# A change to a kernel

A Trainium2 kernel in Tile. Each change is traced through the code before it is run; then its result is given, and at the end why.

## The inputs

From the reference program:

~~~python
D_MODEL = 1024
BATCH = 1
SEQ = 512
DEPTH = 1
HEAD_DIM = 64
Q_BLOCK = 128
A_HEADS = 4
A_PATTERNS = ((128, 1), (512, 4), (2048, 16))
A_GROUPS = 3
A_WIDTH = A_HEADS * HEAD_DIM
B_HEADS = 4
B_WIDTH = B_HEADS * HEAD_DIM
IDX_HEADS = 4
IDX_DIM = 64
TOPK_MAX = 256
C_HEADS = 4
C_WIDTH = C_HEADS * HEAD_DIM
C_LORA_W = 32
C_LORA_A = 32
C_LORA_G = 64
C_LORA_V = 16
C_IN = 3 * C_WIDTH + C_LORA_W + C_LORA_A + C_LORA_G
C_GN_EPS = 64e-5
D_HEADS = 4
D_INNER = D_HEADS * HEAD_DIM
D_GROUPS = 2
D_STATE = 64
D_CONV = 4
D_CHUNK = 128
D_XBC = D_INNER + 2 * D_GROUPS * D_STATE
D_NORM_EPS = 1e-5
N_BRANCH = 4
BRANCH_WIDTH = 256
N_EXPERT_GROUPS = 4
EXPERTS_PER_GROUP = 8
N_EXPERTS = N_EXPERT_GROUPS * EXPERTS_PER_GROUP
TOP_K_EXPERTS = 2
D_EXPERT = 512
MOE_BLOCK = 128
LN_EPS = 1e-5
DEEPNORM_ALPHA = (2 * DEPTH) ** 0.25
DEEPNORM_BETA = (8 * DEPTH) ** -0.25
IN_WIDTH = sum(size for _, size in IN_SEGMENTS)
kernel_name = 'hybrid_gated_dilated_dsa_rwkv7_ssd_hiermoe'
~~~

The reference program's inputs, by name, type and shape:

~~~text
x: float32 [1, 512, 1024]
w_in: float32 [1, 1024, 9160]
c_mu: float32 [1, 896]
c_w0: float32 [1, 256]
c_w2: float32 [1, 32, 256]
c_a0: float32 [1, 256]
c_a2: float32 [1, 32, 256]
c_g2: float32 [1, 64, 256]
c_kk: float32 [1, 256]
c_ka: float32 [1, 256]
c_rk: float32 [1, 4, 64]
c_gn_w: float32 [1, 256]
c_gn_b: float32 [1, 256]
c_v0: float32 [0, 256]
c_v1: float32 [0, 256, 16]
c_v2: float32 [0, 16, 256]
d_conv_w: float32 [1, 4, 512]
d_conv_b: float32 [1, 512]
d_dt_bias: float32 [1, 4]
d_a_log: float32 [1, 4]
d_skip: float32 [1, 4]
d_norm_w: float32 [1, 256]
w_branch: float32 [1, 4, 256, 1024]
w_out: float32 [1, 1024, 1024]
ln1_g: float32 [1, 1024]
ln1_b: float32 [1, 1024]
r_group: float32 [1, 1024, 4]
r_group_b: float32 [1, 4]
r_expert: float32 [1, 1024, 32]
r_expert_b: float32 [1, 32]
e_gate: float32 [1, 32, 1024, 512]
e_up: float32 [1, 32, 1024, 512]
e_down: float32 [1, 32, 512, 1024]
ln2_g: float32 [1, 1024]
ln2_b: float32 [1, 1024]
~~~

## The kernel

This version passes the check below. Parts that the changes do not touch are left out, as marked.

~~~python
import math
from contextlib import ExitStack, nullcontext
import concourse.bass as bass
import concourse.tile as tile
from concourse import mybir
F32 = mybir.dt.float32
F32R = mybir.dt.float32r
BF16 = mybir.dt.bfloat16
I32 = mybir.dt.int32
U32 = mybir.dt.uint32
AF = mybir.ActivationFunctionType
OP = mybir.AluOpType
AX = mybir.AxisListType
PSUM = bass.MemoryType.PSUM
P = 128
T = 512
DM = 1024
# ... lines 18 to 30 left out
def setup_consts(K, tmp):
    nc, tc = K.nc, K.tc
    c = K.const
    K.zero = c.tile([P, 1], F32, name="zero")
# ... lines 35 to 39 left out
    K.eps = c.tile([P, 1], F32, name="eps")
    nc.gpsimd.memset(K.eps, LN_EPS)
    K.diff = K.wst.tile([P, P], F32, name="diff")
    nc.vector.tensor_copy(K.diff, it)
    K.ident = c.tile([P, P], F32, name="ident")
    nc.vector.tensor_scalar(K.ident, K.diff, 0.0, None, op0=OP.is_equal)
    K.tri = K.wst.tile([P, P], F32, name="tri")
    nc.vector.tensor_scalar(K.tri, K.diff, 0.0, None, op0=OP.is_ge)
def load_params(K, prm, tmp):
# ... lines 49 to 52 left out
    K.off = {}
    o = 0
    for i, (name, r) in enumerate(PARAM_ROWS):
        K.off[name] = o
# ... lines 57 to 60 left out
    nc.tensor.transpose(ps, raw, K.ident)
    K.col = tmp.tile([P, P], F32, name="pcol")
    nc.vector.tensor_copy(K.col, ps)
    K.half = tmp.tile([P, P], F32, name="phalf")
    nc.vector.tensor_scalar(K.half, ps, 0.5, None, op0=OP.mult)
# ... lines 66 to 68 left out
    K.pc = pc
    K.omu = tmp.tile([P, 7], F32, name="omu")
    nc.vector.tensor_scalar(K.omu, K.col[:, K.off["mu"]:K.off["mu"] + 7], -1.0, 1.0, op0=OP.mult, op1=OP.add)
    yield
def c_consts(K, sb):
    nc = K.nc
    V = nc.vector
    K.bd1 = sb.tile([P, P], F32, name="bd1")
# ... lines 77 to 79 left out
    K.bdm = sb.tile([P, P], F32, name="bdm")
    V.tensor_scalar(K.bdm, K.bd1, 1.0 / 64, None, op0=OP.mult)
    K.hs = sb.tile([P, 2], F32, name="hs")
    V.memset(K.hs, 0.0)
    V.memset(K.hs[0:64, 0:1], 1.0)
    V.memset(K.hs[64:128, 1:2], 1.0)
    K.mA = sb.tile([P, 2, P], F32, name="mA")
    V.tensor_scalar(K.mA[:, 0, :], K.diff, 0.0, None, op0=OP.is_gt)
    V.tensor_scalar(K.mA[:, 1, :], K.diff, 0.0, None, op0=OP.is_ge)
    V.tensor_tensor(K.mA, K.mA, K.bd1[:, None, :].to_broadcast([P, 2, P]), op=OP.mult)
    K.one = sb.tile([P, P], F32, name="one")
    V.memset(K.one, 1.0)
    K.rst = sb.tile([P, HT], F32, name="rst")
    nc.gpsimd.memset(K.rst, 1.0)
    nc.gpsimd.memset(K.rst.rearrange("p (c s) -> p c s", s=CCH)[:, :, 0:1], 0.0)
    with K.tc.tile_pool(name="ctmp", bufs=1, side="right", reuse_waits="tile") as tp:
# ... lines 96 to 107 left out
        K.lm = sb.tile([P, 2, P], F32, name="lm")
# ... lines 109 to 113 left out
        K.m16 = sb.tile([P, 8], F32, name="m16")
# ... lines 115 to 117 left out
    V = K.nc.vector
    i = pool.tile(list(x.shape), I32, name=name + "i")
    t = pool.tile(list(x.shape), F32, name=name + "t")
    V.tensor_scalar(i, x.bitcast(I32), 1, None, op0=OP.logical_shift_right)
# ... lines 122 to 125 left out
        V.tensor_tensor(t, y, y, op=OP.mult)
        V.tensor_tensor(t, t, x, op=OP.mult)
        V.scalar_tensor_tensor(y, t, 1.5, y, op0=OP.add, op1=OP.mult)
    return y
def head_scale(K, w, PB, nr):
    nc = K.nc
    nrb = w()
    nc.scalar.copy(nrb.rearrange("p (b h s) -> p (b h) s", h=2, s=64),
                   nr.rearrange("p b h -> p (b h)").unsqueeze(2).to_broadcast([P, 4, 64]))
    pn2 = PB()
    for b in range(2):
        nc.tensor.matmul(pn2[:, b * P:(b + 1) * P], nrb[:, b * P:(b + 1) * P], K.ident, start=True, stop=True)
    return pn2
def inverse16(K, AB, X, Y):
    nc = K.nc
    V, G = nc.vector, nc.gpsimd
    wk = K.cwk
    m = K.m16[:, :, None].to_broadcast([P, 8, 16])
# ... lines 144 to 158 left out
    for t in range(1, 16):
        tt = tmp.rearrange("p a b -> p (a b)")[:, 0:t * t].rearrange("p (j s) -> p j s", s=t)
        V.tensor_tensor(tt, xy[:, 0, 0:t, 0:t].rearrange("p s j -> p j s"),
                        bk[:, 0:t, t].unsqueeze(1).to_broadcast([32, t, t]), op=OP.mult)
# ... lines 163 to 169 left out
    for j, dst in enumerate((X, Y)):
        for u in range(4):
            G.tensor_tensor(dst[:, u, :].rearrange("p (b s) -> p b s", s=16),
                            xc[:, j, u].unsqueeze(1).to_broadcast([P, 8, 16]), m, op=OP.mult)
def branch_c(K, ct, hf, z, r, k, v, wl, state, emit):
    nc, tc = K.nc, K.tc
    V, G, A, TE = nc.vector, nc.gpsimd, nc.scalar, nc.tensor
# ... lines 177 to 182 left out
    PB = lambda: ps1.tile([P, HT], F32, name="c1")
# ... lines 184 to 189 left out
    A.activation(lw, pw, AF.Tanh, scale=0.5, bias=K.pc("w0", ct, half=True))
    V.tensor_scalar(lw, lw, C1, C1, op0=OP.mult, op1=OP.add)
# ... lines 192 to 194 left out
    A.activation(a, pa, AF.Tanh, scale=0.5, bias=K.pc("a0", ct, half=True))
    L = w()
    V.tensor_tensor_scan(L, K.rst, lw, 0.0, op0=OP.mult, op1=OP.add)
    lx = lw
    G.tensor_tensor(lx, L, lw, op=OP.subtract)
    A.activation(lx, lx, AF.Exp)
    pi = w()
    A.activation(pi, L, AF.Exp, scale=-1.0)
# ... lines 203 to 210 left out
    for b in range(2):
        TE.matmul(pn[:, b, :], sq[:, b * P:(b + 1) * P], K.hs, start=True, stop=True)
# ... lines 213 to 218 left out
    V.scalar_tensor_tensor(km, km, 1.0, k, op0=OP.add, op1=OP.mult)
# ... lines 220 to 222 left out
    TE.matmul(pbn, K.bd1, rkm, start=True, stop=True)
    bon = wk.tile([P, HT], F32, name="bon", bufs=2)
    V.tensor_tensor(bon, v, pbn, op=OP.mult)
# ... lines 226 to 231 left out
    V.scalar_tensor_tensor(bt, a, 1.0, kk, op0=OP.add, op1=OP.mult)
    G.tensor_tensor(bt, bt, pi, op=OP.mult)
    kt = km
    V.tensor_tensor(kt, km, pi, op=OP.mult)
    mA = K.mA.rearrange("p a t -> p (a t)")[:, None, :].to_broadcast([P, 2, 2 * P])
    AB, AK = [], []
    for src, dst, nm in ((bt, AB, "AB"), (kt, AK, "AK")):
# ... lines 239 to 241 left out
        end = prod(0, 0)
        for h, b in ((1, 0), (0, 1), (1, 1)):
            with tc.issue_after(end.ins):
                end = prod(h, b)
        for h in range(2):
            m_ = wk.tile([P, 2, 2, P], F32, name=f"{nm}{h}", bufs=K.cu_bufs)
            V.tensor_tensor(m_.rearrange("p b a t -> p b (a t)"), ps[h], mA, op=OP.mult)
            dst.append(m_)
    RW = wk.tile([P, 2, 2, 2, 64], F32, name="RW", bufs=K.cu_bufs)
    nat = wk.tile([P, 2, 3, P], F32, name="nat", bufs=K.cu_bufs)
    for b in range(2):
        bs_ = slice(b * P, b * P + P)
        pt = P4()
        for j, src in enumerate((ar[:, b, 0, :], bt[:, bs_], kt[:, bs_], v[:, bs_])):
            TE.transpose(pt[:, j, :], src, K.ident)
        A.copy(RW[:, b, :, 0, :], pt[:, 0, :].rearrange("p (h j) -> p h j", h=2))
        A.copy(nat[:, b], pt[:, 1:4, :])
    PB = lambda: ps2.tile([P, HT], F32, name="c2")
# ... lines 260 to 265 left out
    for lv in range(2):
        ps = P4()
        for u, (h, b) in enumerate(hb):
            TE.matmul(ps[:, u, :], AB[h][:, b, 0, :], X[:, u, :], start=True, stop=True)
        V.tensor_tensor(U, ps, K.lm[:, lv, None, :].to_broadcast([P, 4, P]), op=OP.mult)
# ... lines 271 to 275 left out
        pv = P4()
        for u in range(4):
            TE.matmul(pv[:, u, :], U[:, u, :], Y[:, u, :], start=True, stop=True)
        V.tensor_tensor(Y, Y, pv, op=OP.add)
# ... lines 280 to 285 left out
    for u, (h, b) in enumerate(hb):
# ... lines 287 to 354 left out
    pg = PB()
    TE.matmul(pg, wl[64:128, ct, :], z[64:128], start=True, stop=True)
    g = w()
    A.copy(g, pg)
# ... lines 359 to 361 left out
    TE.matmul(pm, K.bdm, y, start=True, stop=True)
    V.tensor_tensor(y, y, pm, op=OP.subtract)
# ... lines 364 to 366 left out
    for b in range(2):
        TE.matmul(pn[:, b, :], sq[:, b * P:(b + 1) * P], K.hs, start=True, stop=True)
# ... lines 369 to 371 left out
    V.tensor_tensor(y, y, pn2, op=OP.mult)
# ... lines 373 to 376 left out
def branch_d(K, xb, z, dt4, prm, emit):
    nc, tc = K.nc, K.tc
    V, G, A, TE = nc.vector, nc.gpsimd, nc.scalar, nc.tensor
    psb = K.psb
    with ExitStack() as st:
# ... lines 382 to 384 left out
        for i, n in enumerate(("dtb", "alog", "skip")):
            nc.scalar.dma_start(out=rows[:, i, :], in_=prm[n].rearrange("(o h) -> o h", o=1).to_broadcast([P, 4]))
# ... lines 387 to 389 left out
        V.tensor_tensor(v, dt4, rows[:, 0:1, :].to_broadcast([P, 4, 4]), op=OP.add)
# ... lines 391 to 394 left out
        V.tensor_scalar(u, e, 1.0, None, op0=OP.add)
# ... lines 396 to 399 left out
        V.tensor_scalar(mz, u, 0.0, None, op0=OP.is_equal)
        V.tensor_tensor(u, u, mz, op=OP.add)
        V.reciprocal(u, u)
        V.tensor_tensor(l, l, u, op=OP.mult)
        V.tensor_tensor(l, l, mz, op=OP.add)
        V.tensor_tensor(l, l, e, op=OP.mult)
        dt = sb.tile([P, 4, 4], F32, name="dt")
        V.scalar_tensor_tensor(dt, v, 0.0, l, op0=OP.max, op1=OP.add)
        da = sb.tile([P, 4, 4], F32, name="da")
        V.scalar_tensor_tensor(da, dt, -1.0, nea[:, None, :].to_broadcast([P, 4, 4]), op0=OP.mult, op1=OP.mult)
# ... lines 410 to 420 left out
        A.activation(yn, z, AF.Tanh, scale=0.5)
        V.scalar_tensor_tensor(z, yn, 1.0, z, op0=OP.add, op1=OP.mult)
# ... lines 423 to 427 left out
        for i, m in enumerate((K.tri, K.one)):
# ... lines 429 to 433 left out
        V.tensor_tensor(ecs[:, 1], pcc[:, 1], cc, op=OP.subtract)
# ... lines 435 to 437 left out
        for c in range(NB):
            cs = slice(c * P, c * P + P)
            pt = psb.tile([P, 3, P], F32, name="pb")
            for i in range(3):
                TE.transpose(pt[:, i, :], xc[:, i, cs], K.ident)
# ... lines 443 to 447 left out
            G.tensor_tensor(xd, hv(xs), dt[:, c, :].unsqueeze(2).to_broadcast([P, 4, 64]), op=OP.mult)
            pr = psb.tile([P, 4, P], F32, name="pb")
            for h in range(4):
                TE.matmul(pr[:, h, :], da[:, c, h:h + 1].to_broadcast([P, P]), K.tri, start=True, stop=True)
            cr = wk.tile([P, 4, P], F32, name="dcr", bufs=1)
            A.copy(cr, pr)
            dec = wk.tile([P, 4, P], F32, name="ddg")
            for h in range(4):
                V.tensor_scalar(dec[:, h, :], cr[:, h, :], cc[:, c, h:h + 1], 0.0, op0=OP.subtract, op1=OP.min)
            A.activation(dec, dec, AF.Exp)
            ec = ecs[:, :, c, :]
            pg = psb.tile([P, 4, P], F32, name="pb")
            pg1 = psb.tile([P, 4, P], F32, name="pb")
            for g, t_ in ((0, pg), (1, pg1)):
# ... lines 462 to 464 left out
            V.tensor_tensor(gm[:, 0], pg[:, 0], K.tri, op=OP.mult)
            V.tensor_tensor(gm[:, 1], pg1[:, 0], K.tri, op=OP.mult)
            for g in range(2):
                V.tensor_tensor(dec[:, 2 * g:2 * g + 2], dec[:, 2 * g:2 * g + 2],
                                gm[:, g:g + 1, :].to_broadcast([P, 2, P]), op=OP.mult)
# ... lines 470 to 473 left out
            G.tensor_tensor(y, hv(xs), rows[:, 2, :].unsqueeze(2).to_broadcast([P, 4, 64]), op=OP.mult)
            V.tensor_tensor(y, y, py, op=OP.add)
            if c > 0:
# ... lines 477 to 479 left out
                V.tensor_tensor(yo, po, ec[:, 0, :].unsqueeze(2).to_broadcast([P, 4, 64]), op=OP.mult)
                V.tensor_tensor(y, y, yo, op=OP.add)
            if c < NB - 1:
                G.tensor_tensor(xd, xd, ec[:, 1, :].unsqueeze(2).to_broadcast([P, 4, 64]), op=OP.mult)
# ... lines 484 to 500 left out
        V.tensor_tensor(yg, yg, ss.rearrange("p b g -> p (b g)").unsqueeze(2).to_broadcast([P, 8, P]), op=OP.mult)
        for ct in range(2):
            pt = psb.tile([P, T], F32, name="pb")
            for c in range(NB):
                TE.transpose(pt[:, c * P:c * P + P], yn[:, c, ct * P:ct * P + P], K.ident)
# ... lines 506 to 508 left out
def branch_b(K, st, q, k, v, iq, ik, iw, emit):
    nc, tc = K.nc, K.tc
    V, G, A, TE = nc.vector, nc.gpsimd, nc.scalar, nc.tensor
    psb = K.psb
    MARK, OUT = -3.4e38, -3.0e38
# ... lines 514 to 516 left out
    V.tensor_scalar(cau, K.diff, 0.0, OUT, op0=OP.is_gt, op1=OP.mult)
    cau2 = sb.tile([P, P], F32, name="cau2")
    V.tensor_scalar(cau2, K.diff, 0.0, NEG, op0=OP.is_gt, op1=OP.mult)
    bias = [cau2, None, None, None]
    for i in range(1, NB):
        n = P * (i + 1)
        qs = slice(i * P, i * P + P)
        acc = wk.tile([P, T], F32, name="acc", bufs=1)
        for h in range(4):
# ... lines 526 to 530 left out
            if h == 0:
                V.tensor_scalar(acc[:, :n], r[:, :n], iw[:, i, h:h + 1], 0.0, op0=OP.mult, op1=OP.add)
            else:
                V.scalar_tensor_tensor(acc[:, :n], r[:, :n], iw[:, i, h:h + 1], acc[:, :n],
                                       op0=OP.mult, op1=OP.add)
        G.tensor_tensor(acc[:, n - P:n], acc[:, n - P:n], cau, op=OP.add)
        w2 = wk.tile([P, T], F32, name="wk2", bufs=1)
        src, dst = acc, w2
# ... lines 539 to 547 left out
    for i in range(NB):
# ... lines 549 to 554 left out
        for h in range(4):
# ... lines 556 to 564 left out
            for j in range(i + 1):
                TE.transpose(pt[:, j * P:j * P + P], s[:, j * P:j * P + P], K.ident)
# ... lines 567 to 573 left out
        V.tensor_tensor(o, po, ls.unsqueeze(2).to_broadcast([P, 4, 64]), op=OP.mult)
        pt = psb.tile([P, 2, P], F32, name="pb")
        for ct in range(2):
            TE.transpose(pt[:, ct, :], o[:, 2 * ct:2 * ct + 2, :].rearrange("p h q -> p (h q)"), K.ident)
# ... lines 578 to 582 left out
    V = nc.vector
# ... lines 584 to 608 left out
def branch_a(K, st, q, k, v1, v2, v3, emit):
    nc, tc = K.nc, K.tc
    V, G, A, TE = nc.vector, nc.gpsimd, nc.scalar, nc.tensor
# ... lines 612 to 616 left out
    for i in range(NB):
# ... lines 618 to 629 left out
        for h in range(4):
# ... lines 631 to 647 left out
            for j in range(nj):
                TE.transpose(pt[:, j, :], s[:, j * P:j * P + P], K.ident)
            TE.transpose(pt[0:nk, 2, :], s[:, o2:o2 + nk], K.ident)
            TE.transpose(pt[0:nk, 3, :], s[:, o3:o3 + nk], K.ident)
# ... lines 652 to 662 left out
        V.reciprocal(ls, ls)
        o = wk.tile([P, 4, 64], F32, name="ao")
        V.tensor_tensor(o, po, ls.unsqueeze(2).to_broadcast([P, 4, 64]), op=OP.mult)
        pt = psb.tile([P, 2, P], F32, name="pb")
        for ct in range(2):
            TE.transpose(pt[:, ct, :], o[:, 2 * ct:2 * ct + 2, :].rearrange("p h q -> p (h q)"), K.ident)
            A.copy(oT[ct][:, i * P:i * P + P].rearrange("p (w r) -> p r w", r=4),
                   pt[:, ct, :].rearrange("p (r w) -> p r w", r=4))
    for ct in range(2):
        emit(ct, oT[ct])
NE = 32
DE = 512
CAP = 64
NS = 4
ND = NE - NS
TILES = (((14, 32), (15, 32), (16, 32), (17, 32)), ((2, 64), (3, 64)), ((4, 64), (5, 64)), ((0, 96), (27, 32)),
         ((6, 64), (7, 64)), ((8, 64), (9, 64)), ((18, 32), (19, 32), (20, 32), (21, 32)), ((1, 96), (26, 32)),
         ((10, 64), (11, 64)), ((22, 32), (23, 32), (24, 32), (25, 32)), ((12, 64), (13, 64)))
RESIDUAL = (2, 6)
NL = 8 + NE
FAR = 3e38
HALF = 2048
# ... lines 685 to 691 stand in the diff
    K.gb = K.wst.tile([P, 2, NL], F32, name="gbw")
    for j, n in enumerate(("lg", "lb")):
        ps = K.psb.tile([P, NL], F32, name="pb")
        for k in range(8):
            TE.matmul(ps, K.pc(n, k).to_broadcast([P, P]), wr[:, k, :], start=k == 0, stop=k == 7)
        if j:
            V.tensor_tensor(K.gb[:, 1], ps, rb, op=OP.add)
        else:
            V.tensor_copy(K.gb[:, 0], ps)
    o = K.off["lg"]
    V.tensor_tensor(wr, wr, K.col[:, o:o + 8].unsqueeze(2).to_broadcast([P, 8, NL]), op=OP.mult)
def router_product(K, x1, wr, b, k0, n, pl):
    TE = K.nc.tensor
    pt = K.psr.tile([P, n, P], F32, name="pr")
    for i in range(n):
        kt = k0 + i
        TE.transpose(pt[:, i, :], x1[:, b, kt * P:kt * P + P], K.ident)
    xt = K.rwk.tile([P, n, P], F32, name="rxt", bufs=2)
    K.nc.scalar.copy(xt, pt)
    def rest():
        for i in range(n):
            TE.matmul(pl, xt[:, i, :], wr[:, k0 + i, :], start=False, stop=k0 + i == 7, skip_group_check=True)
    return rest
def route_tiles(K, R):
    V, TE = K.nc.vector, K.nc.tensor
    keep = K.rsb
# ... lines 718 to 728 left out
    z = K.zero.to_broadcast([P, P])
# ... lines 730 to 733 left out
    R.pp = ps[:, 4 * NL:].rearrange("p (b n) -> p b n", n=NE)
def choose(K, R, b):
    nc = K.nc
    V, TE = nc.vector, nc.tensor
# ... lines 738 to 741 left out
        V.match_replace(out=out, in_to_replace=R.m8[:, i, b, :], in_values=vals, imm_value=-FAR)
# ... lines 743 to 746 left out
    V.scalar_tensor_tensor(e0.rearrange("p (g e) -> p g e", g=4), g[:, 0:4].unsqueeze(2).to_broadcast([P, 4, 8]), NEG,
# ... lines 748 to 754 left out
    for q in (b, NB)[:1 + (b == NB - 1)]:
        for c in range(b + 1):
            TE.matmul(R.pp[:, q, :], K.trib if c == q else K.oneb, R.ohs[:, c, :], start=False, stop=c == b,
                      skip_group_check=True)
    st = sb.tile([P, 2, NS], F32, name="rst", bufs=2)
    p_ = R.pp[:, b, 0:NS]
# ... lines 761 to 763 left out
    V.tensor_tensor(R.st[:, b, :, 0:NS], R.oh[:, :, b, 0:NS], st[:, 0:1].to_broadcast([P, 2, NS]), op=OP.mult)
    V.tensor_reduce(R.sl0[:, :, b], R.st[:, b], axis=AX.X, op=OP.add)
    yield
    V.tensor_copy(R.pos[:, b:b + 1 + (b == NB - 1), :], R.pp[:, b:b + 1 + (b == NB - 1), :])
    yield
def gates(K, R):
    V, A = K.nc.vector, K.nc.scalar
    sb = K.rwk
    s4 = lambda n: sb.tile([P, 4], F32, name=n)
    bc = lambda t, n: t.unsqueeze(2).to_broadcast([P, 4, n])
# ... lines 774 to 776 left out
    V.tensor_tensor(ge, gl, bc(gm, 4), op=OP.subtract)
    A.activation(ge, ge, AF.Exp)
    gs = s4("rgs")
    V.tensor_reduce(gs, ge, axis=AX.X, op=OP.add)
    e2 = s4("re2")
    V.tensor_tensor(e2, m2, m1, op=OP.subtract)
    A.activation(e2, e2, AF.Exp)
    den = s4("rden")
    V.scalar_tensor_tensor(den, e2, 1.0, gs, op0=OP.add, op1=OP.mult)
    R.g = [K.rsb.tile([P, 4], F32, name=f"rgt{j}") for j in range(2)]
    V.reciprocal(R.g[0], den)
    V.tensor_tensor(R.g[1], R.g[0], e2, op=OP.mult)
def at_place(K, R, sq, places=slice(0, ND)):
    K.nc.vector.tensor_tensor(sq, R.rank[:, None, :].to_broadcast(sq.shape),
                              K.plan[:, 0, places].unsqueeze(2).to_broadcast(sq.shape), op=OP.is_equal)
def load_order(K, R):
    V = K.nc.vector
    sb, keep = K.rwk, K.rsb
    ds_ = slice(NS, NE)
    key = sb.tile([P, ND], F32, name="rkey")
    V.scalar_tensor_tensor(key, R.pos[:, 4, ds_], float(NE), K.iof[:, ds_], op0=OP.mult, op1=OP.subtract)
# ... lines 798 to 800 left out
    for h in (slice(0, nh), slice(nh, ND)):
        V.tensor_tensor(sq, key[:, None, :].to_broadcast([P, nh, ND]), key[:, h].unsqueeze(2).to_broadcast([P, nh, ND]),
                        op=OP.is_gt)
        V.tensor_reduce(R.rank[:, h], sq, axis=AX.X, op=OP.add)
    for h in (slice(0, nh), slice(nh, ND)):
        at_place(K, R, sq, h)
        V.tensor_tensor(sq, sq, K.iof[:, None, ds_].to_broadcast([P, nh, ND]), op=OP.mult)
        V.tensor_reduce(key[:, h], sq, axis=AX.X, op=OP.add)
    R.order = keep.tile([P, ND], I32, name="rord")
    K.oend = V.tensor_copy(R.order, key).ins
def router(K, R):
    nc = K.nc
    V, G, A = nc.vector, nc.gpsimd, nc.scalar
    sb, keep = K.rwk, K.rsb
# ... lines 815 to 824 left out
    for o, h in ((key, slice(0, nh)), (k2, slice(nh, ND))):
        at_place(K, R, sq, h)
        V.tensor_tensor(sq, sq, K.plan[:, 1, h].unsqueeze(2).to_broadcast([P, nh, ND]), op=OP.mult)
        V.tensor_reduce(o, sq.rearrange("p q e -> p e q"), axis=AX.X, op=OP.add)
    V.tensor_tensor(key, key, k2, op=OP.add)
# ... lines 830 to 834 left out
    V.tensor_scalar(ki[1], ki[0], 8, None, op0=OP.logical_shift_right)
    V.tensor_scalar(ki[2], ki[0], 255, None, op0=OP.bitwise_and)
    V.tensor_copy(base[:, ds_], ki[1])
    V.tensor_copy(cap[:, ds_], ki[2])
    slots, left = sb.tile([P, 4, NE], F32, name="rslots"), sb.tile([P, 4, NE], F32, name="rleft")
    V.tensor_tensor(slots, pos[:, 0:4, :], base[:, None, :].to_broadcast([P, 4, NE]), op=OP.add)
    V.tensor_tensor(left, pos[:, 0:4, :], cap[:, None, :].to_broadcast([P, 4, NE]), op=OP.subtract)
    w3 = sb.tile([P, 4, NE], F32, name="rw3")
    R.slot, lf = [], []
    for j in range(2):
        sl = keep.tile([P, 4], F32, name=f"rsl{j}")
        l_, ov = s4(f"rlf{j}"), s4(f"rov{j}")
        V.tensor_tensor(w3, OH[j], left, op=OP.mult)
        V.tensor_reduce(l_, w3, axis=AX.X, op=OP.add)
        V.tensor_tensor(w3, OH[j], slots, op=OP.mult)
        V.tensor_reduce(sl, w3, axis=AX.X, op=OP.add)
        V.tensor_scalar(ov, l_, 0.0, 1e6, op0=OP.is_ge, op1=OP.mult)
        V.tensor_tensor(sl, sl, ov, op=OP.add)
        R.slot.append(sl)
        lf.append((l_, ov))
    nbk, over = row("rnbk"), row("rover")
    V.tensor_tensor(over, cnt, cap, op=OP.subtract)
    o8 = sb.tile([P, NE, 8], F32, name="ro8", tag="rsq", bufs=1, padded_shape=[P, ND * ND // 16, 8])
    V.tensor_tensor(o8, over.unsqueeze(2).to_broadcast([P, NE, 8]), K.thr[:, None, :].to_broadcast([P, NE, 8]),
                    op=OP.is_gt)
    V.tensor_reduce(nbk, o8, axis=AX.X, op=OP.add)
# ... lines 861 to 863 left out
    V.tensor_tensor_scan(R.bend, one, nbk, 0.0, op0=OP.mult, op1=OP.add)
    ob = row("rob")
    V.tensor_tensor(ob, R.bend, nbk, op=OP.subtract)
    R.oslot = []
    for j in range(2):
        l_, ov = lf[j]
        oj = keep.tile([P, 4], F32, name=f"ro{j}")
        V.tensor_tensor(w3, OH[j], ob[:, None, :].to_broadcast([P, 4, NE]), op=OP.mult)
        V.tensor_reduce(oj, w3, axis=AX.X, op=OP.add)
        V.scalar_tensor_tensor(oj, oj, float(P), l_, op0=OP.mult, op1=OP.add)
        V.scalar_tensor_tensor(oj, ov, -1e6, oj, op0=OP.add, op1=OP.add)
        R.oslot.append(oj)
def onehots(K, s, base, D, bs=range(NB)):
    V = K.nc.vector
    n = D.shape[2]
    sj = []
    for j in range(2):
        sj.append(s[j])
# ... lines 882 to 889 left out
def slot_gates(K, sj, g, c):
    V = K.nc.vector
# ... lines 892 to 894 left out
    for b in range(NB):
# ... lines 896 to 899 left out
        K.gend = V.tensor_tensor(G, G, t, op=OP.add).ins
        o.append(G)
    return o
class Gather:
    def __init__(self, K, xh, xl, D, pool=None):
        self.K, self.xh, self.xl, self.D = K, xh, xl, D
# ... lines 906 to 908 left out
        self.pool = pool or K.psm
    def part(self, h, b):
        TE, D, per = self.K.nc.tensor, self.D, self.per
# ... lines 912 to 920 left out
    def evac(self, h, xe):
        K = self.K
        for i in range(self.per):
# ... lines 924 to 927 left out
            else:
                self.end = K.nc.vector.tensor_scalar(xe[:, k, :], self.ps[h][:, i, :], g, b, op0=OP.mult, op1=OP.add)
# ... lines 930 to 934 left out
def expert_block(K, xe, gts, w, ex, out_acc, parts=((0, T), (T, DM)), done=None, spare=None, mid={}, fill=(),
                 first=False):
    nc, tc = K.nc, K.tc
    V, G, A, TE = nc.vector, nc.gpsimd, nc.scalar, nc.tensor
    psm, wk = K.psm, K.mwk
    pg = psm.tile([P, T], F32, name="pg", bufs=1)
    pu = psm.tile([P, T], F32, name="pu", bufs=1)
    for kind, ps in ((0, pg), (1, pu)):
        for kt in range(8):
            for e, c in ex:
                end = TE.matmul(ps[c, :], xe[:, kt, c], w(e, kind, kt, 0, T), start=kt == 0, stop=kt == 7,
                                skip_group_check=True)
            for f_ in mid.get((kind, kt), ()):
                with tc.issue_after(end.ins):
                    f_()
    h = wk.tile([P, T], F32, name="hh", tag="hh", bufs=1)
    K.send = A.activation(h, pg, AF.Silu).ins
    K.hend = V.tensor_tensor(h, h, pu, op=OP.mult).ins
    for f_ in fill[0:1]:
        f_(end.ins)
    pt = psm.tile([P, 4, P], F32, name="pm")
    for f in range(4):
        end = TE.transpose(pt[:, f, :], h[:, f::4], K.ident)
    hT = wk.tile([P, 4, P], F32, name="hT", tag="hh", bufs=1)
    A.copy(hT, pt)
    for f_ in fill[1:2]:
        f_(end.ins)
    pt = psm.tile([P, 4, P], F32, name="pm")
    for b, g in enumerate(gts):
        TE.transpose(pt[:, b, :], g, K.ident)
    DT = wk.tile([P, 4, P], F32R, name="DT", bufs=1)
    dg = wk.tile([P, 1], F32, name="dg", bufs=2)
    V.tensor_reduce(dg, pt, axis=AX.XY, op=OP.add)
    V.tensor_scalar(DT, pt, 0.0, None, op0=OP.not_equal)
    py = [psm.tile([P, T], F32, name="py", bufs=2) for _ in range(2)]
    at = lambda c0, c1: py[c0 // T][:, c0 % T:(c1 - 1) % T + 1]
# ... lines 971 to 974 left out
    def halves(c0, c1):
        if spare is not None:
            yh, yl = (spare[1][:, j * DM + c0:j * DM + c1] for j in range(2))
        else:
            yh, yl = (K.mwk2.tile([P, c1 - c0], F32R, name=n, tag=n, bufs=1, padded_shape=[P, T]) for n in ("yh", "yl"))
        K.yend = A.activation(yh, at(c0, c1), AF.Copy, scale=dg).ins
        V.scalar_tensor_tensor(yl, at(c0, c1), dg, yh.bitcast(F32), op0=OP.mult, op1=OP.subtract)
        return yh, yl
    def combine(i, c0, c1, yh, yl):
        for b in range(NB):
            ps = psm.tile([P, c1 - c0], F32, name="pm", padded_shape=[P, T])
            TE.matmul(ps, DT[:, b, :], yh, start=True, stop=False)
            end = TE.matmul(ps, DT[:, b, :], yl, start=False, stop=True)
# ... lines 988 to 990 left out
            elif spare is not None and (b, i) in POOLED:
                s = spare[0][:, POOLED.index((b, i)) % 8, 0:c1 - c0]
# ... lines 993 to 996 left out
            if done is not None:
                done(b, i)
        return end.ins
    if done is None:
# ... lines 1001 to 1004 left out
        return [lambda i=i, c=c: combine(i, *c, *ys[i]) for i, c in enumerate(parts)]
    ys = {}
    cend = end.ins
    for s in SEQ if spare is not None else ("p0", "c0", "p1", "c1"):
        i = int(s[1])
        c = parts[i]
        with tc.issue_after(cend) if s == "p1" else nullcontext():
# ... lines 1012 to 1017 left out
def split(K, hi, lo, src, eng):
# ... lines 1019 to 1023 left out
    nc.vector.tensor_tensor(lo, src, hi.bitcast(F32), op=OP.subtract)
def moe(K, xh, xl, out_acc, R, d0, residual, rest, load, load_rows, load_cols, small, last, ews):
    nc, tc = K.nc, K.tc
    V, G, A, TE = nc.vector, nc.gpsimd, nc.scalar, nc.tensor
# ... lines 1028 to 1030 left out
    tiles = [((2 * i, CAP), (2 * i + 1, CAP)) for i in range(NS // 2)] + list(TILES)
    nt = len(tiles)
    def strips(t):
        w_ = min(n_ for _, n_ in t)
        o = []
        for i, (_, n_) in enumerate(t):
            for _ in range(n_ // w_):
                o.append((i, slice(w_ * len(o), w_ * len(o) + w_)))
# ... lines 1039 to 1044 left out
    def rows(q, D, after):
        xe = K.mwk.tile([P, 8, min(2, nt - 2 * q) * P], F32, name="xe", tag="xe", bufs=1, padded_shape=[P, 8, 2 * P])
        if q:
            with tc.issue_after(after):
# ... lines 1049 to 1053 left out
    def slot(j, shape, dt, name):
        return ews[j].tile(shape, dt, name=name, tag=f"w{j}", padded_shape=[P, HALF // math.prod(shape[2:]), *shape[2:]])
    def overflow():
        sb = K.osb
        st = sb.tile([P, 8], F32, name="ost")
        for j in range(2):
            V.tensor_copy(st[:, 4 * j:4 * j + 4], R.oslot[j])
        vv = sb.tile([P, 2], F32, name="ovv")
        V.memset(vv, 0.0)
        ni = sb.tile([P, 1], I32, name="oni")
        V.tensor_copy(ni, R.bend[:, NE - 1:NE])
        n = nc.values_load(ni[0:1, 0:1], min_val=0, max_val=15, skip_runtime_bounds_check_because=why)
        with tc.For_i(0, n, 1):
            t = sb.tile([P, NE], F32, name="ot")
            ei = sb.tile([P, 2], F32, name="oei")
            V.tensor_scalar(t, R.bend, vv[:, 0:1], None, op0=OP.is_le)
            V.tensor_reduce(ei[:, 0:1], t, axis=AX.X, op=OP.add)
            ej = sb.tile([P, 1], I32, name="oej")
            V.tensor_scalar(ej, ei[:, 0:1], float(NE - 1), None, op0=OP.min)
            e = num(ej[0:1, 0:1])
            D = slot(6, [P, 4, P], F32R, "D1")
            sj = onehots(K, [st[:, 0:4], st[:, 4:8]], 0, D)
            xe = slot(7, [P, 8, P], F32, "xe1")
            Gather(K, xh, xl, D).all(xe)
            expert_block(K, xe, slot_gates(K, sj, R.g, 0), lambda e_, kind, k, c0, c1: small(kind, e, k, c0),
                         [(0, slice(0, P))], out_acc,
# ... lines 1080 to 1085 stand in the diff
    quad = [spots(0)]
    xe = rows(0, None, None)
    prev = []
    n = o = 0
    for pr, tl in enumerate(tiles):
        end = pr == nt - 1
        ne = len(tl)
        if pr < NS // 2:
            es = [e for e, _ in tl]
        else:
            es = [num(R.order[0:1, o + i:o + i + 1]) for i in range(ne)]
            o += ne
        wt = {}
        for kind in range(2 if end else 3):
            for q in range(2):
                for i in range(ne):
                    wt[i, kind, q] = load(n, kind, es[i], q) if not (end and kind and q) else None
                    n += 1
        if end:
            for r in range(2):
                for i in range(2):
                    wt[i, 1, 1] = load_rows(n - 2 + i, 1, es[i], 1, r, wt[i, 1, 1])
            for c0, c1 in LAST:
# ... lines 1109 to 1115 stand in the diff
            if end:
                return wt[e, 2, c0 // T][:, k * T + c0 % T:k * T + (c1 - 1) % T + 1]
            return wt[e, 2, k // 2][:, k % 2 * DM + c0:k % 2 * DM + c1]
        sj = quad[pr // 2][1]
        h = pr % 2
        cs = slice(h * P, h * P + P)
        gts = []
        def early(after):
            if pr == 0:
                with tc.issue_after(d0[1].end.ins):
                    load_order(K, R)
                with tc.issue_after(K.oend):
                    gates(K, R)
            gts.extend(slot_gates(K, sj, R.g, h * P))
            if end:
                with tc.issue_after(K.send):
                    root()
        def late(after):
            nonlocal xe
            if pr == 0:
                with tc.issue_after(K.hend):
                    rest()
            elif not end:
                with tc.issue_after(after):
                    prev[1]()
# ... lines 1141 to 1150 stand in the diff
def moe_consts(K, tmp):
    nc, c = K.nc, K.const
    i2 = tmp.tile([P, 256], I32, name="i2")
    nc.gpsimd.iota(i2, pattern=[[1, 256]], base=0, channel_multiplier=0)
    K.iof = c.tile([P, 256], F32, name="iof")
    nc.vector.tensor_copy(K.iof, i2)
    K.thr = c.tile([P, 8], F32, name="thr")
    nc.vector.tensor_scalar(K.thr, K.iof[:, 0:8], float(P), None, op0=OP.mult)
    K.sbase = c.tile([P, NS], F32, name="sbase")
    nc.vector.tensor_scalar(K.sbase, K.iof[:, 0:NS], float(CAP), 1.0, op0=OP.mult, op1=OP.add)
    K.trib = c.tile([P, P], BF16, name="trib")
    nc.vector.tensor_scalar(K.trib, K.diff, 0.0, None, op0=OP.is_gt)
    K.oneb = c.tile([P, P], BF16, name="oneb")
    nc.vector.memset(K.oneb, 1.0)
    K.one1 = c.tile([P, 1], F32, name="one1")
    nc.vector.memset(K.one1, 1.0)
def moe_plan(K):
    nc = K.nc
    K.plan = K.rsb.tile([P, 2, ND], F32, name="plan")
    pi = K.rsb.tile([P, 2, ND], I32, name="plani")
    flat = [x for t in TILES for x in t]
    first = [CAP * NS + P * i + sum(n for _, n in t[:j]) for i, t in enumerate(TILES) for j in range(len(t))]
    for i, vals in enumerate(([r for r, _ in flat], [256 * f + n for f, (_, n) in zip(first, flat)])):
# ... lines 1174 to 1184 left out
class Proj:
    def __init__(self, K, w_in, xh, xl):
        self.K, self.w, self.xh, self.xl = K, w_in, xh, xl
# ... lines 1188 to 1191 left out
    def piece(self, rows, cols):
        K = self.K
        n = sum(c for _, c in cols)
        tl = lambda p, name, dt, bufs, w=260: p.tile([P, 2, n], dt, name=name, tag=name, bufs=bufs, padded_shape=[P, 2, w])
        raw = tl(K.rawp, "wraw", F32, K.raw_bufs)
# ... lines 1197 to 1200 left out
        hi, lo = (tl(K.wst, name, F32R, K.hi_bufs, K.hi_cols) for name in ("whi", "wlo"))
        split(K, hi, lo, raw, "a")
        return hi, lo
    def chans(self, cols, evac, before=lambda: None):
        K = self.K
        TE = K.nc.tensor
        n = sum(c for _, c in cols) // P
        ps = [K.psa.tile([P, T], F32, name="mm", tag="mm") for _ in range(n)]
        for kq, (hi, lo) in enumerate(self.pieces(cols)):
            for i in range(n):
                cs = slice(i * P, i * P + P)
                for k in range(2):
# ... lines 1213 to 1215 left out
                    end = TE.matmul(ps[i], lo[:, k, cs], self.xh[:, kk, :], start=False, stop=kk == 7)
        self.end = end.ins
# ... lines 1218 to 1220 left out
    def toks(self, cols, sel, evac):
        K = self.K
        TE = K.nc.tensor
        n = sum(c for _, c in cols)
        pcs = list(self.pieces(cols))
        for b in range(NB):
            ps = K.psa.tile([P, T], F32, name="mm", tag="mm")
            s = sel(b)
            for kq, (hi, lo) in enumerate(pcs):
# ... lines 1230 to 1235 left out
def out_product(K, pj, first, pool, xh, xl, evac, mid):
    TE = K.nc.tensor
    def one(ps, b, kk, k, hi, lo, start, stop):
# ... lines 1239 to 1241 left out
        pj.end = TE.matmul(ps, xl[:, kk, s], hi[:, k, :], start=False, stop=stop and kk == 7,
                           skip_group_check=True).ins
    for c in range(2):
        ps = [K.psa.tile([P, 2, 256], F32, name="mm", tag="mm") for _ in range(2)]
        for kq, (hi, lo) in enumerate(pj.pieces([(c * 256, 256)]) if c else first):
# ... lines 1247 to 1252 left out
    K.wst, K.hi_bufs, K.hi_cols = pool, 4, 256
    pcs.append(list(pj.pieces([(768, 256)])))
    for b in range(NB):
        for c, pc in zip((2, 3), pcs):
            ps = K.psa.tile([P, 256], F32, name="mm", tag="mm", padded_shape=[P, T])
            for kq, (hi, lo) in enumerate(pc):
                for k in range(2):
                    one(ps, b, 2 * kq + k, k, hi, lo, True, True)
                if kq == 1 and b > 1:
                    mid()
            evac(c, b, ps)
def row_bcast(eng, dst, src):
    eng.dma_start(out=dst, in_=src.rearrange("(o h) -> o h", o=1).to_broadcast(dst.shape))
class Norm:
    def __init__(self, K, x, parts):
        self.K, self.x, self.parts = K, x, parts
        self.st, self.rs = {}, {}
    def stats(self, b, i):
        K, (c0, c1) = self.K, self.parts[i]
        if b not in self.st:
            self.st[b] = K.lnw.tile([P, len(self.parts), 6], F32, name="lnst", bufs=4, padded_shape=[P, 4, 6])
        K.nc.vector.bn_stats(out=self.st[b][:, i, :], in_=self.x[:, b, c0:c1])
    def coef(self, b, shift=True):
        K = self.K
        V, A = K.nc.vector, K.nc.scalar
        rs = self.rs[b] = K.lnw.tile([P, 4], F32, name="lnrs", bufs=4)
        V.bn_aggr(out=rs[:, 2:4], in_=self.st[b])
        A.activation(rs[:, 0:1], rs[:, 3:4], AF.Sqrt, bias=K.eps)
# ... lines 1281 to 1284 left out
def layer_kernel(tc, a, out):
    nc = tc.nc
    V, G, A, TE = nc.vector, nc.gpsimd, nc.scalar, nc.tensor
# ... lines 1288 to 1297 left out
    with top:
# ... lines 1299 to 1313 left out
        for b in range(NB):
            x0 = x0p.tile([P, DM], F32, name="x0", bufs=4)
            nc.sync.dma_start(out=x0, in_=xv[:, b, :])
            for h in range(2):
                pt = (K.psa.tile([P, 4, P], F32, name="mm", tag="mm") if h else
                      K.psb.tile([P, 4, P], F32, name="pb"))
                for i in range(4):
                    kt = 4 * h + i
                    TE.transpose(pt[:, i, :], x0[:, kt * P:kt * P + P], K.ident)
                ks, ts = slice(4 * h, 4 * h + 4), slice(b * P, b * P + P)
                end = A.copy(xh[:, ks, ts], pt)
                V.tensor_tensor(xl[:, ks, ts], pt, xh[:, ks, ts].bitcast(F32), op=OP.subtract)
        prm = load_params(K, {"mu": a["c_mu"][0], "w0": a["c_w0"][0], "a0": a["c_a0"][0], "kk": a["c_kk"][0],
# ... lines 1327 to 1329 left out
                        "lg": a["ln1_g"][0], "lb": a["ln1_b"][0]}, K.wst)
# ... lines 1331 to 1350 left out
        with tc.issue_after(end.ins):
# ... lines 1352 to 1417 left out
        def fetch(st, p_, names):
            o = []
            for n in names:
                t_ = p_.tile(list(sd[n].shape), F32, name="i" + n)
                nc.scalar.dma_start(out=t_, in_=sd[n])
                o.append(t_)
# ... lines 1424 to 1427 left out
        ai = pool(ast, "ai")
        aq = fetch(ast, ai, [f"aq{g}" for g in range(3)])
        ak = fetch(ast, ai, [f"ak{g}" for g in range(3)])
        av = fetch(ast, ai, [f"av{g}" for g in range(3)])
        branch_a(K, ast, [[t_[:, c].rearrange("p (b r w) -> p b r w", r=4, w=32) for c in range(2)] for t_ in aq],
                 [[t_[:, c].rearrange("p (r j) -> p r j", r=4) if g else t_[:, c] for c in range(2)]
                  for g, t_ in enumerate(ak)], av[0], av[1], av[2], put(0))
        bst.close()
        ast.close()
        K.msb = pool(top, "msb", "right")
        K.lnw = pool(top, "lnw", "right", bufs=2)
        K.rsb = pool(top, "rsb", "right")
        x1 = acc = K.msb.tile([P, 4, DM], F32, name="acc")
        nc.scalar.dma_start(out=x1, in_=xv)
        R = Ctx()
        wr = K.wst.tile([P, 8, NL], F32, name="wr")
        V.memset(wr[:, :, 4:8], 0.0)
        nc.gpsimd.dma_start(out=wr[:, :, 0:4], in_=a["r_group"][0].rearrange("(k p) c -> p k c", p=P))
        nc.gpsimd.dma_start(out=wr[:, :, 8:NL], in_=a["r_expert"][0].rearrange("(k p) c -> p k c", p=P))
        rb = K.wst.tile([P, NL], F32, name="rb")
        V.memset(rb[:, 4:8], -FAR)
        row_bcast(nc.gpsimd, rb[:, 0:4], a["r_group_b"][0])
# ... lines 1450 to 1458 stand in the diff
        wsrc = (a["e_gate"][0], a["e_up"][0], a["e_down"][0])
        def wview(kind, e):
            src = wsrc[kind][e:e + 1] if isinstance(e, int) else wsrc[kind][bass.ds(e, 1)]
            return src.rearrange("e (p k) f -> p (e k f)", p=P)
        early = {}
        def half(n):
            j = n % len(ews)
            return ews[j].tile([P, HALF], F32, name=f"w{j}", tag=f"w{j}")
        def load_early(m, after):
            n, q = m // 2, m % 2
            if not q:
                early[n] = half(n)
            cq = slice(q * 1024, q * 1024 + 1024)
            V.tensor_copy(early[n][:, cq][:, 0:1], after)
            h0 = n // 2 % 2 * HALF
            nc.sync.dma_start(out=early[n][:, cq], in_=wview(n // 4, n % 2)[:, h0 + q * 1024:h0 + q * 1024 + 1024])
        mT = gp.tile([P, 8, T], F32, name="mT")
        for it, n in enumerate((3, 2, 1, 0)):
            oh = gp.tile([P, 2, T], F32R, name="oh")
            ol = gp.tile([P, 2, T], F32R, name="ol")
            for k in range(2):
# ... lines 1480 to 1482 left out
                V.scalar_tensor_tensor(ol[:, k, :], oT, 0.5, oh[:, k, :].bitcast(F32), op0=OP.mult, op1=OP.subtract)
            for jp in range(4):
# ... lines 1485 to 1506 left out
                pj.chans([(OFF_G + n * DM + jp * 256, 256)], ev)
# ... lines 1508 to 1528 left out
        def load_cols(n, e, c0, c1, t_):
            t_ = half(n) if t_ is None else t_
            cut = lambda ap, c: ap.rearrange("p (f c) -> p f c", f=4)[:, :, c:c + c1 - c0]
            K.lend = nc.sync.dma_start(out=cut(t_, c0 % T), in_=cut(wview(2, e), c0)).ins
            return t_
        def small(kind, e, k, c0):
            t_ = ews[5].tile([P, T], F32, name="wsm", tag="w5", padded_shape=[P, HALF])
            o = k * (T, T, DM)[kind] + c0
# ... lines 1537 to 1546 left out
        n1 = Norm(K, x1, [(c, c + 256) for c in range(0, DM, 256)])
        ga = Gather(K, xh, xl, D, psq)
        def ev(c, b, ps):
# ... lines 1550 to 1556 left out
            todo.append(lambda: logits(c, b))
        def logits(c, b):
            fin = router_product(K, x1, wr, b, 2 * c, 2, R.pl[:, b])
            todo.append(lambda: sums(c, b, fin))
        def sums(c, b, fin):
# ... lines 1562 to 1565 left out
            V.scalar_tensor_tensor(lg, K.gb[:, 0], rs[:, 1:2], K.gb[:, 1], op0=OP.mult, op1=OP.add)
# ... lines 1567 to 1571 left out
        def wait(n, f):
            todo.append(f if not n else lambda: wait(n - 1, f))
        def normed(b):
            rs = n1.rs[b]
            for h in range(2):
# ... lines 1577 to 1581 left out
                G.tensor_tensor(xl[:, :, js], xb, xh[:, :, js].bitcast(F32), op=OP.subtract)
# ... lines 1583 to 1589 left out
        def run():
            n = len(todo)
            with tc.issue_after(wo.end):
                for f in todo[:n]:
                    f()
            del todo[:n]
        todo, late = [], []
        parts = [(h, b) for b in range(NB) for h in range(4)]
        out_product(K, wo, first, wst2, xh, xl, ev, run)
        run()
        for n in (2, 6):
            early_parts(n)
            run()
        early_parts(len(parts))
        lst.close()
        wst2st.close()
        wst.close()
        ew2 = [pool(top, f"ew2{i}", "right") for i in range(6)]
        ews += [ew2[i] for i in (2, 3, 5, 0, 1, 4)]
        K.mwk = pool(top, "mwk", bufs=2)
        rst = ExitStack()
        K.rwk = pool(rst, "rw2")
        ps1.close()
        K.psm = pool(top, "psm", bufs=4, space=PSUM)
        K.osb = K.rsb
        def residual(i):
            gb = [K.psm.tile([P, T], F32, name="pm") for _ in range(2)]
# ... lines 1617 to 1623 stand in the diff
                    cs = slice(i * T + q * 256, i * T + q * 256 + 256)
                    g_, b_ = (t_[:, q * 256:q * 256 + 256] for t_ in gb)
                    t = K.mwk2.tile([P, 256], F32, name="rt", bufs=1)
                    js = slice(b * P + 64 * i + 32 * q, b * P + 64 * i + 32 * q + 32)
                    part = lambda x: x[:, :, js].bitcast(F32).rearrange("p k j -> p j k")
                    V.tensor_tensor(t.rearrange("p (j k) -> p j k", k=8), part(xh), part(xl), op=OP.add)
                    V.scalar_tensor_tensor(t, t, ALPHA, g_, op0=OP.mult, op1=OP.mult)
                    V.tensor_tensor(t, t, acc[:, b, cs], op=OP.add)
                    V.scalar_tensor_tensor(acc[:, b, cs], b_, ALPHA, t, op0=OP.mult, op1=OP.add)
        def rest():
            router(K, R)
            rst.close()
            K.mwk2 = pool(top, "mwk2")
# ... lines 1637 to 1647 stand in the diff
            outs = {}
            def done(b, i):
                n2.stats(b, i)
                if i < len(LAST) - 1:
                    return
                rs = n2.coef(b, False)
                dev, mean = rs[:, 0:1], rs[:, 2:3]
# ... lines 1655 to 1661 stand in the diff
                    else:
# ... lines 1663 to 1673 stand in the diff
        'r_group', 'r_group_b', 'r_expert', 'r_expert_b', 'e_gate', 'e_up', 'e_down', 'ln2_g', 'ln2_b']
def kernel(**inputs):
    import numpy as np
    import concourse.bacc as bacc
    from concourse.bass_utils import run_bass_kernel_spmd
    nc = bacc.Bacc("TRN2", target_bir_lowering=False, num_devices=1)
    arrays, args = {}, {}
    for n in _INS:
        v = np.ascontiguousarray(inputs[n])
        arrays["in_" + n] = v
        args[n] = nc.dram_tensor("in_" + n, v.shape, mybir.dt.from_np(v.dtype), kind="ExternalInput").ap()
    out = nc.dram_tensor("out_0", (1, T, DM), F32, kind="ExternalOutput").ap()
    with tile.TileContext(nc) as tc:
        layer_kernel(tc, args, out)
    r = run_bass_kernel_spmd(nc, [arrays], core_ids=[0])
    return r.results[0]["out_0"]
~~~

## The check

Each version is built for the chip and then run in the instruction-level simulator with its race detector on. The run must end, and the outputs must be finite and agree with the reference within bounds. A version can fail by a data race, a semaphore race, a deadlock, NaN or inf, wrong values, a read of memory that it has not written, or a refusal by the build. The simulator fills memory that was never written with NaN and refuses most reads of bytes that still belong to an earlier tile. Tile gives a tile its slot at its first write; tiles of one tag take their slots in the order in which the code first writes them, while other ready work may be reordered; a deadlock over slots is found when the kernel is built.

## Change 1, to the kernel above

~~~diff
--- before.py
+++ after.py
@@ -685,7 +685,7 @@
 LAST = tuple((c, c + 256) for c in range(0, 1024, 256))
 SEQ = ("p0", "c0", "p1", "p2", "c1", "p3", "c2", "c3")
 POOLED = [(b, i) for i in range(3) for b in (1, 3)]
-APPLY = ("pp", "pv", "pv", "vv")
+APPLY = ("pp", "pp", "pp", "vv")
 OUT = [(1, 0), (2, 0), (0, 0), (3, 0), (1, 1), (3, 1), (0, 1), (2, 1)]
 def router_weights(K, wr, rb):
     V, TE = K.nc.vector, K.nc.tensor
@@ -1080,6 +1080,7 @@
                          done=lambda b, i: None)
             V.tensor_scalar(vv[:, 0:1], vv[:, 0:1], 1.0, None, op0=OP.add)
             V.tensor_scalar(st, st, -float(P), None, op0=OP.add)
+            gain()
             for b in range(NB):
                 for i in range(len(LAST)):
                     done(b, i)
@@ -1109,7 +1110,7 @@
                 for i in range(2):
                     q = c0 // T
                     wt[i, 2, q] = load_cols(n + 2 * q + i, es[i], c0, c1, wt.get((i, 2, q)))
-            done, root, spare = last(n + 4, K.lend)
+            done, root, gain, spare = last(n + 4, K.lend)
         def w(e, kind, k, c0, c1):
             if kind < 2:
                 return wt[e, kind, k // 4][:, k % 4 * T:k % 4 * T + T]
@@ -1141,10 +1142,13 @@
             if pr in RESIDUAL:
                 with tc.issue_after(after):
                     residual(RESIDUAL.index(pr))
+            if end:
+                with tc.issue_after(after):
+                    gain()
             if h and not end:
                 quad.append(spots(pr // 2 + 1))
                 xe = rows(pr // 2 + 1, quad[-1][0], after)
-        mid = {(0, 7): prev[:1], (1, 3): prev[1:] if end else []} if pr else {}
+        mid = ({(0, 3): prev[:1], (0, 7): prev[1:]} if end else {(0, 7): prev[:1]}) if pr else {}
         prev = expert_block(K, xe[:, :, cs], gts, w, strips(tl), out_acc,
                             **(dict(parts=LAST, done=done, spare=spare) if end else {}), mid=mid, fill=(early, late), first=pr == 0)
     overflow()
@@ -1450,9 +1454,10 @@
         row_bcast(nc.gpsimd, rb[:, 8:NL], a["r_expert_b"][0])
         moe_plan(K)
         K.ln1c = K.rsb.tile([P, 2, 8], F32, name="ln1c")
-        K.gb8 = K.rsb.tile([8, T // 2], F32, name="gb8")
+        K.gb8 = K.rsb.tile([12, T // 2], F32, name="gb8")
+        for i, n in enumerate(("ln1_g", "ln1_b", "ln2_g")):
+            nc.gpsimd.dma_start(out=K.gb8[4 * i:4 * i + 4, :], in_=a[n][0].rearrange("(r c) -> r c", r=4))
         for i, n in enumerate(("ln1_g", "ln1_b")):
-            nc.gpsimd.dma_start(out=K.gb8[4 * i:4 * i + 4, :], in_=a[n][0].rearrange("(r c) -> r c", r=4))
             nc.gpsimd.dma_start(out=K.ln1c[:, i, :], in_=a[n][0].rearrange("(p k) -> p k", p=P))
         ew1 = pool(top, "ew1", "right")
         ews = [ew1] * 10
@@ -1617,7 +1622,7 @@
             for j in range(2):
                 for q in range(2):
                     r = 4 * j + 2 * i + q
-                    TE.matmul(gb[j][:, 256 * q:256 * q + 256], K.ident[0:8, r:r + 1].to_broadcast([8, P]), K.gb8,
+                    TE.matmul(gb[j][:, 256 * q:256 * q + 256], K.ident[0:12, r:r + 1].to_broadcast([12, P]), K.gb8,
                               start=True, stop=True)
             for b in range(NB):
                 for q in range(2):
@@ -1637,11 +1642,18 @@
         ov = out[0].rearrange("(b p) c -> p b c", p=P)
         def last(n, after):
             tl = lambda m: ews[m % len(ews)].tile([P, 2, DM], F32, name="yo", tag=f"w{m % len(ews)}")
-            gb = tl(n)
+            b2 = tl(n)[:, 0, :]
             with tc.issue_after(after):
-                row_bcast(nc.sync, gb[:, 0, :], a["ln2_g"][0])
-                row_bcast(nc.sync, gb[:, 1, :], a["ln2_b"][0])
-            g2, b2 = gb[:, 0, :], gb[:, 1, :]
+                row_bcast(nc.sync, b2, a["ln2_b"][0])
+            g2 = []
+            def gain():
+                g2.clear()
+                for h, tag in enumerate(("pg", "pu")):
+                    g2.append(K.psm.tile([P, T], F32, name=tag, bufs=1))
+                    for q in range(2):
+                        r = 8 + 2 * h + q
+                        TE.matmul(g2[h][:, 256 * q:256 * q + 256], K.ident[0:12, r:r + 1].to_broadcast([12, P]), K.gb8,
+                                  start=True, stop=True)
             ys = [tl(n + 1), tl(n + 2)]
             n2 = Norm(K, acc, LAST)
             root = K.lnw.tile([P, 1], F32, name="lnw0", bufs=1)
@@ -1655,7 +1667,7 @@
                 for h in range(2):
                     hs = slice(h * T, h * T + T)
                     y = ys[b // 2][:, b % 2, hs]
-                    V.scalar_tensor_tensor(y, acc[:, b, hs], mean, g2[:, hs], op0=OP.subtract, op1=OP.mult)
+                    V.scalar_tensor_tensor(y, acc[:, b, hs], mean, g2[h], op0=OP.subtract, op1=OP.mult)
                     if APPLY[b][h] == "p":
                         A.mul(y, y, dev)
                         G.tensor_tensor(y, y, b2[:, hs], op=OP.add)
@@ -1663,11 +1675,11 @@
                         V.scalar_tensor_tensor(y, y, dev, b2[:, hs], op0=OP.mult, op1=OP.add)
                     outs[b, h] = y
                 if b == NB - 1:
-                    for b, h in OUT:
-                        nc.sync.dma_start(out=ov[:, b, h * T:h * T + T], in_=outs[b, h])
+                    for i, (b, h) in enumerate(OUT):
+                        (nc.sync, nc.scalar)[i % 2].dma_start(out=ov[:, b, h * T:h * T + T], in_=outs[b, h])
             spare = tl(n + 3).rearrange("p a (b c) -> p (a b) c", c=256)
             j = (n + 4) % len(ews)
-            return done, lambda: A.activation(root, K.eps, AF.Sqrt), (spare, ews[j].tile([P, 2 * DM], F32R, name="ye", tag=f"w{j}"))
+            return done, lambda: A.activation(root, K.eps, AF.Sqrt), gain, (spare, ews[j].tile([P, 2 * DM], F32R, name="ye", tag=f"w{j}"))
         moe(K, xh, xl, acc, R, (sl0, ga), residual, rest, load, load_rows, load_cols, small, last, ews)
 _INS = ['x', 'w_in', 'c_mu', 'c_w0', 'c_w2', 'c_a0', 'c_a2', 'c_g2', 'c_kk', 'c_ka', 'c_rk', 'c_gn_w', 'c_gn_b',
         'd_conv_w', 'd_conv_b', 'd_dt_bias', 'd_a_log', 'd_skip', 'd_norm_w', 'w_branch', 'w_out', 'ln1_g', 'ln1_b',
~~~

### Trace

1. Hunks, in order.
- `APPLY` changes from ("pp","pv","pv","vv") to ("pp","pp","pp","vv"): engine choice in `done`.
- `overflow` gains a `gain()` call between the `st` update and its `done` calls.
- `last` returns four values; moe unpacks `done, root, gain, spare`.
- `late` calls `gain()` on the last tile. `mid` moves prev[0] to (0,3) and prev[1] to (0,7) on the last tile.
- `K.gb8` grows from 8 to 12 partitions; three DMAs fill it, while `ln1c` keeps its own loop.
- `residual` contracts over 12 rows.
- `last` drops the ln2_g DMA; `gain` builds ln2_g in PSUM tags "pg" and "pu".
- `done` reads `g2[h]`. Output DMAs alternate between sync and scalar.

2. `APPLY`. Does the "p" branch meet an illegal operand? It runs `A.mul(y, y, dev)` and `G.tensor_tensor(y, y, b2[:, hs], op=OP.add)`. `y` is a slice of `ys` and `b2` of a `w` tile, both SBUF, so GpSimd touches no PSUM. Rows b=1 and 2, h=1 now compute (acc-mean)*g*dev+b2 in two instructions rather than one. The formula is unchanged.

3. gb8 contents. i=0 fills rows 0-3 with ln1_g, i=1 rows 4-7 with ln1_b, i=2 rows 8-11 with ln2_g, each 4 x 256 = 1024 values. All 12 rows are therefore written. A start at partition 8 is a DMA destination, not a compute operand. Bytes per partition stay at 256 x 4 = 1024. `ln2_g` is in `_INS`.

4. `residual`. r = 4j + 2i + q runs 0..7. The stationary operand `K.ident[0:12, r:r+1].to_broadcast([12, P])` is one only at row r. The added rows 8-11 contribute 0 times ln2_g, which is finite and loaded. Both operands start at partition 0 with 12 rows. The result is what 8 rows gave.

5. `gain` indices. h=0: r = 8, 9; h=1: r = 10, 11. Row 8+2h+q holds ln2_g[256(2h+q) : +256], and goes to columns 256q of `g2[h]`. So g2[0] holds channels 0-511 and g2[1] 512-1023, matching `hs = slice(h * T, h * T + T)`. Each matmul is 256 fp32 wide, and each tile is 512 fp32, one bank.

Does the second `start=True` damage the first half of that bank? The Trainium skill's PSUM page says the first-matmul flag clears the written bits over the bank but leaves the data. Neither half accumulates further, so both survive.

6. PSUM space and slots. pg 1 + pu 1 + pm 4 + py 2 = 8 banks. `gain` reuses tags "pg" and "pu" with bufs=1 and shape [P, T], so no bank is added.

Could the new pg tile wait for ever? Its slot needs the old pg released. The only reader is `K.send = A.activation(h, pg, AF.Silu)`; pu's is `K.hend`. `late` is invoked at `for f_ in fill[1:2]` after the four transposes of `h`, and those already need both readers. `issue_after(after)` names the last of those transposes, which depends on nothing in `gain`. No cycle arises.

7. Lifetime of g2. The first reader is `done(b, i)` at i = 3, reached from the combines in `expert_block`, after `late` has run. So `g2` has two entries by then: `gain` is traced before any `done`. `V.scalar_tensor_tensor(y, acc[:, b, hs], mean, g2[h], ...)` has one SBUF tensor, one PSUM tensor and a pointer scalar. The two-PSUM-inputs trap does not apply, and the start partitions are all 0.

8. Overflow loop. With n = 0 the loop is skipped and the earlier outputs stand. With n = 1: the inner `expert_block` writes new pg and pu tiles, which must wait until the earlier g2 has been read by the last `done`; those reads precede it in code and hang on nothing in the loop. Its `done=lambda b, i: None` reads no g2. Then `gain()` clears the list and takes pg and pu again after Silu and the product, and `done(b, i)` reads the refreshed tiles. In a second trip pg waits on those V reads. Without this call the readers would have met overwritten slots; with it, `g2.clear()` renews the handles.

9. Names. `gain` is assigned in moe when `end` is true; `late` uses it under `if end:`, and `overflow` runs after the tile loop. `done` itself refers to the list `g2`, which `gain` mutates rather than rebinds, so the closure sees the new tiles.

10. `mid`. There are 2+11 = 13 tiles, so the last has pr = 12. `prev` has two entries, from `parts` of two. At pr = 12, prev[0] follows kind 0, kt 3 and prev[1] kind 0, kt 7. Both are run exactly once, because `late` calls `prev[1]()` only when `not end`. For pr 1..11, (0,7) still gets prev[:1], and the dropped (1,3) entry was an empty list.

Could the earlier place deadlock? prev[1] may need yh (bufs=1), released by prev[0]'s matmuls, which come earlier in code. The pm order is prev[0], prev[1], then the `h` transposes, as before. The new DT (bufs=1) is first written after both. How the 1001-1004 lines fill `ys` is left out, but nothing there depends on the next tile's kind-1 matmuls on the printed lines. The pg accumulation is in another bank from pm.

11. `last` tiles. Loads total 30 x 6 + 2 x 4 = 188, so n+4 = 192. `len(ews)` is 10+6 = 16, giving b2 in w0, ys in w1 and w2, spare in w3, ye in w4. Overflow uses w5, w6 and w7, so b2 survives it. The unwritten half of b2's tile has no reader: `b2 = tl(n)[:, 0, :]`.

12. Output DMAs. `for i, (b, h)` overwrites the parameter `i`, which is not read afterwards. `outs` holds all eight keys at b = 3, as `done` has run for b = 0..3. Are an overflow trip's DMAs ordered with the earlier ones to the same DRAM? Queue order would not suffice by the skill's DMA page. However, each new `y` write waits for the old DMA's read of that same tile by completion, and the new DMA waits for `y`. Both queues accept a plain same-type copy.

13. Weighing. No fault is found. The riskiest new access is V's read of `g2[h]` in banks shared by tag with pg and pu, especially in the overflow loop; the `gain()` before the `done` calls closes it. What remains is the left-out lines around `combine` under the earlier `mid` places. The forecast is that the version passes.

Verdict before the run: it passes the check (chance of passing: 87 in 100).

### Result

The version passed the check. It also gave the right result on a Trainium2 chip.

## Why change 1 passed

A near version deadlocked:

~~~text
DeadlockException: Deadlock detected!
Tile wsm_11213 (needed by I-11214, InstDMACopy from kernel.py::1541) is waiting for a slot of tag 'w5' of pool 'ew1' (bufs=1); all of that tag's slots are held by wsm_11210.
Tile pg_11208 (needed by I-11212, InstMatmult from kernel.py::945) is waiting for a slot of tag 'pg' (without tag= or offset=, a tile's tag is its name) of pool 'psm' (bufs=1); all of that tag's slots are held by pg_10876.
If the tiles on a line above must be live at the same time, raise bufs= for their tag or give some of them another tag.
  line 1696, in kernel: with tile.TileContext(nc) as tc:
~~~

From that version to this one:

~~~diff
--- before.py
+++ after.py
@@ -1081,4 +1081,5 @@
             V.tensor_scalar(vv[:, 0:1], vv[:, 0:1], 1.0, None, op0=OP.add)
             V.tensor_scalar(st, st, -float(P), None, op0=OP.add)
+            gain()
             for b in range(NB):
                 for i in range(len(LAST)):
@@ -1647,4 +1648,5 @@
             g2 = []
             def gain():
+                g2.clear()
                 for h, tag in enumerate(("pg", "pu")):
                     g2.append(K.psm.tile([P, T], F32, name=tag, bufs=1))
~~~

The risky place is `overflow`. Its `expert_block` opens `pg = psm.tile([P, T], F32, name="pg", bufs=1)`, and `gain` takes its tiles by the same tags with `bufs=1`. The `done(b, i)` calls that follow in the loop body read `g2[h]`.

In the near version `overflow` had no `gain()`, so those calls still read the tiles made in `late`. The old "pg" tile therefore could not be released until after the block, which itself needs that slot. The message shows this: `pg_11208`, needed by `I-11212`, waits for the slot held by `pg_10876`, which is likely `gain`'s tile from the last tile of experts. The `w5` line likely follows: `wsm_11210` is read by the blocked matmul `I-11212` itself, and `wsm_11213` waits for its slot.

In the passing version the old tiles' last readers are the `done` calls of the last `expert_block`, all before the loop. `gain()` then runs after the block and before the new `done` calls. `g2.clear()` is equally needed: appending alone would leave `g2[0]` and `g2[1]` as the old tiles (not run).

The rule, from the message and the code: a tile of a one-slot tag holds the slot for ever if a read of it waits on the write of a later tile of that tag.

The trace in hindsight. The forecast was right, and step 8 decided it, with step 9's point that `g2` is mutated and not rebound.

Step 8 has one false clause: "Without this call the readers would have met overwritten slots". Tile does not give the slot away while a reader remains; the near version stopped in the build with `Deadlock detected!`. Step 2 miscounts: with the shared first `V.scalar_tensor_tensor`, the whole formula takes three instructions rather than two; only the part after it goes from one to two.

Recounted and sound: 8 banks in step 6, 188 loads in step 11, the ring length 16, rows 8 to 11 in step 5. Step 10 rested partly on left-out lines around `ys`; the pass settles that the earlier `mid` places build without a slot cycle and race-free in the simulator. The chip run gave the right result as well.

To carry over. When a value moves into a PSUM tag with `bufs=1` that a later block also uses, check every reader traced after that block: a reader that waits on the block's write of that tag must not read the old tile; here the value is made again there, and the handle the reader uses is the new one.
